# A change to a kernel

A Trainium2 kernel in raw Bass. Each change is traced through the code before it is run; then its result is given, and at the end why.

## The inputs

From the reference program:

~~~python
D_MODEL = 1024
BATCH = 1
SEQ = 1024
DEPTH = 1
GRID_W = 64
CTX_LEN = 256
D_MIX = D_MODEL
D_MLSTM = D_MIX // 2
D_CONV = D_MIX - D_MLSTM
M_HEADS = 4
V_DIM = D_MLSTM // M_HEADS
QK_DIM = V_DIM // 2
D_QK = M_HEADS * QK_DIM
N_GATES = 4 * M_HEADS
CHUNK = 128
CONV_WIDTH = 31
N_EXPERTS = 64
TOP_K = 8
D_EXPERT = D_MODEL // 4
D_SHARED = D_EXPERT
ROUTE_SCALE = 2.5
EXPERT_BLOCK = 128
EPS = 1e-6
IN_SPLITS = (D_QK, 2 * D_QK, 2 * D_QK + D_MLSTM, 2 * D_QK + 2 * D_MLSTM,
             2 * D_QK + 2 * D_MLSTM + N_GATES, 2 * D_QK + 2 * D_MLSTM + N_GATES + D_CONV)
D_IN = 2 * D_QK + 2 * D_MLSTM + N_GATES + 2 * D_CONV
CHUNK_2 = 64
LEFT_CHUNKS = 8
BAND = LEFT_CHUNKS + 1
ATTN_HEADS = 8
HEAD_DIM = 64
D_ATTN = ATTN_HEADS * HEAD_DIM
MAX_REL = 256
REL_FUTURE = CHUNK_2 - 1
N_REL = REL_FUTURE + MAX_REL + 1
D_SSM = D_MODEL // 2
SSM_GROUP = 16
SSM_GROUPS = D_SSM // SSM_GROUP
SSM_STATE = 64
STEP_MIN = 0.001
STEP_MAX = 0.1
N_BRANCH = 2
N_GROUPS = 4
TOP_K_2 = 2
def setup_inputs(seed=0):
    out = dict(first_inputs(seed))
    for name, value in second_inputs(seed + 1).items():
        if name != "x":
            out[name + "_2"] = value
    return out
def setup_inputs(seed=0):
    import zlib
    import numpy as np
    out = dict(_drawn_inputs(seed))
    spreads = {}
    factors = {'conv_ln_b': 2.819,
     'mix_norm_gain_2': 3.657,
     'b_gate_2': 8.0,
     'q_gain_2': 8.0,
     'k_gain_2': 5.985,
     'rel_bias_2': 5.44,
     'ssm_lambda_re_2': 64.0,
     'ssm_log_step_2': 18.887,
     'ssm_b_re_2': 31.728,
     'ssm_b_im_2': 24.624,
     'ssm_c_re_2': 28.848,
     'ssm_c_im_2': 24.952,
     'b_glu_2': 23.275,
     'group_bias_2': 46.705,
     'expert_bias_2': 33.413,
     'ssm_lambda_im_2': 6.289,
     'ffn_norm_gain_2': 4.721}
    for name, (base, spread) in spreads.items():
        noise = np.random.default_rng([zlib.crc32(name.encode()), seed]).standard_normal(out[name].shape)
        drawn = base * np.exp(spread * noise) if base else spread * noise
        out[name] = jnp.asarray(drawn.astype(out[name].dtype))
    for name, factor in factors.items():
        out[name] = (out[name] * factor).astype(out[name].dtype)
    return out
~~~

## The kernel

This version passes the check below. Parts that the changes do not touch are left out, as marked.

~~~python
import math
from contextlib import ExitStack
import concourse.bass as bass
from concourse import mybir
F32 = mybir.dt.float32
F32R = mybir.dt.float32r
I32 = mybir.dt.int32
ACT = mybir.ActivationFunctionType
ALU = mybir.AluOpType
AX_X = mybir.AxisListType.X
P = 128
D = 1024
KD = D // P
T = 1024
# ... lines 15 to 37 left out
        self.sem, self.n = nc.alloc_semaphore(name), 0
    def then(self, ins):
        self.n += 1
        return ins.then_inc(self.sem, 1)
# ... lines 42 to 51 left out
    sb = lambda name, shape, dt=F32: nc.alloc_sbuf_tensor(name, shape, dt)
    s.psum = nc.alloc_psum_tensor("psum", [P, 8 * 512], F32)
    s.bank = [s.psum[:, i * 512:(i + 1) * 512] for i in range(8)]
    s.ident = sb("ident", [P, P])
# ... lines 56 to 64 left out
    s.x_at = -(-nc.sbuf_base // 32) * 32
# ... lines 66 to 81 left out
def sem(s, name):
    s.sems.append(s.nc.alloc_semaphore(name))
    return s.sems[-1]
# ... lines 85 to 203 left out
        self.s, self.at, self.slots, self.part, self.gain_row = s, at, slots, part, gain_row
# ... lines 205 to 207 left out
    def load(self, pool):
        A, s = self.s.A, self.s
        src = A["w_ada"][0].rearrange("(h k p) n -> h p k n", p=P, h=2)
        for h in range(2):
            c0 = (2 + 3 * h) * D
            pool.dma_start(s.gpost[:, h, :], A["b_ada"][0:1, c0:c0 + D].to_broadcast([P, D])).then_inc(self.rows_in, 16)
        n_gain = 0
        for q in range(2 * self.TILES):
            j, kh = divmod(q, 2)
            if q >= 2:
                pool.wait_ge(self.ada_used, q - 1)
            c0 = 2 * D + j * 512
            pool.dma_start(self.slots[q % 2], src[kh][:, :, c0:c0 + 512]).then_inc(self.ada_in[q % 2], 16)
            if kh == 0 and (2 + j // 2) % 3 == 2:
                if n_gain:
                    pool.wait_ge(self.finished, n_gain if n_gain < 3 else self.TILES - 1)
                name = ("g_post_mix", "g_post_ffn")[n_gain // 2]
                pool.dma_start(self.gain_row[:, :], A[name][0:1, (j % 2) * 512:(j % 2) * 512 + 512].to_broadcast([P, 512])).then_inc(self.gain_in, 16)
                n_gain += 1
# ... lines 227 to 232 left out
        to = self.part[:, j % 2, :]
# ... lines 234 to 265 left out
def stage_norm(s, name, src, n_tiles, dst, gain, shift, loaded=None, rows_to=None, sums=None, keep=None):
# ... lines 267 to 273 left out
        normed, turned, moved_a, moved_v = (sem(s, f"{name}_{x}") for x in ("normed", "turned", "moved_a", "moved_v"))
# ... lines 275 to 342 left out
        turned, moved_a, moved_v, kept, src_kept, shift_set = (sem(s, f"{name}_{x}") for x in ("turned", "moved_a", "moved_v", "kept", "src_kept", "shift_set"))
# ... lines 344 to 427 left out
    for j, before in reversed(list(enumerate((8, 10, 12, 14, 16, 18, 42, 45)))):
# ... lines 429 to 436 left out
    for kind, _, _ in plan:
        count[kind in by_act] += 1
        place.append(count[kind in by_act])
# ... lines 440 to 442 left out
        w_in = A["w_in"][0].rearrange("(k p) n -> p k n", p=P)
# ... lines 444 to 460 left out
                def load(slot, c0, signal, to=0, n=512):
                    for k in range(0, KD, 4):
                        sp.dma_start(ring[:, slot, k:k + 4, to:to + n], w_in[:, k:k + 4, c0:c0 + n]).then_inc(signal, 16)
# ... lines 464 to 676 left out
    sb = lambda name, shape: s.mixer.enter_context(nc.sbuf_tensor(name, shape, F32))
# ... lines 678 to 694 left out
    s.E, s.EM, s.MX, s.EI, s.EN, s.WS, s.EA = (sb(n, [P, STEPS, 2, H1]) for n in ("E", "EM", "MX", "EI", "EN", "WS", "EA"))
    s.M = sb("M", [P, STEPS + 1, 2, H1])
    s.NMT = sb("NMT", [NCOL, P])
def stage_mlstm(s):
# ... lines 699 to 709 left out
    with nc.sbuf_tensor("neg_mask", [P, 2, P], F32) as neg_mask, \
# ... lines 711 to 720 left out
        with nc.Block() as block:
# ... lines 722 to 790 left out
            def _(act):
# ... lines 792 to 800 left out
                for u, (j, d, h) in enumerate(units):
# ... lines 802 to 804 left out
                    if v >= 0:
# ... lines 806 to 808 left out
                        act.activation(inter[:, v % 2, :], s.bank[2 + v % 2][:, 256:256 + W], ACT.Copy,
                                       scale=s.EI[:, j, d, h:h + 1]).then_inc(inter_ready, 1)
# ... lines 811 to 865 left out
def stage_mix(s):
    nc, A = s.nc, s.A
    N = 512
    with nc.sbuf_tensor("sqh", [P, NT, D_V], F32) as sqh, nc.sbuf_tensor("norm_g", [P, D_V], F32) as norm_g, \
# ... lines 870 to 872 left out
        h_ready, turned, moved_v, moved_a = (sem(s, f"x_{x}") for x in ("h_ready", "turned", "moved_v", "moved_a"))
        mean_done, centred, squared, var_done, y_inv, y_root, y_ready = (sem(s, f"x_{x}") for x in ("mean_done", "centred", "squared", "var_done", "y_inv", "y_root", "y_ready"))
# ... lines 875 to 959 left out
class Post:
    def __init__(self, s, name, y, post, stack, loaded=None, x_back=None):
# ... lines 962 to 964 left out
        self.ss = stack.enter_context(s.nc.sbuf_tensor(f"{name}_pss", [P, NT], F32))
        self.summed, self.inverted, self.rooted, self.scaled, self.x_summed = (
            sem(s, f"{name}_p_{x}") for x in ("summed", "inverted", "rooted", "scaled", "x_summed"))
        self.added = [sem(s, f"{name}_p_added_{x}") for x in ("v", "p")]
    def scalar(self, act, t):
        one = self.ss[:, t:t + 1]
# ... lines 971 to 986 left out
    def vector(self, dve, t):
        one = self.ss[:, t:t + 1]
# ... lines 989 to 999 left out
def stage_out(s, name, src_T, src_low, w_src, post, x_src=None, bias_src=None, src_high=None):
    nc = s.nc
    with ExitStack() as stack:
        sb = lambda n, shape: stack.enter_context(nc.sbuf_tensor(f"{name}_{n}", shape, F32))
        with nc.sbuf_tensor(f"{name}_w_low", [P, KD, D], F32) as w_low:
            pass
        w, w_high = sb("w", [P, KD, D]), sb("w_high", [P, KD, D])
# ... lines 1007 to 1012 left out
        w_in = [sem(s, f"{name}_w_in{i}") for i in range(KD // 2)]
# ... lines 1014 to 1017 left out
        R = lambda ap: ap.bitcast(F32R)
# ... lines 1019 to 1022 left out
        with nc.Block() as block:
            @block.sync
            def _(sp):
                src = w_src.rearrange("(k p) n -> p k n", p=P)
# ... lines 1027 to 1076 left out
            def _(dve):
                for k in range(0, KD, 2):
                    src_part(dve, k)
                    dve.wait_ge(w_cut, k // 2 + 1)
                    dve.tensor_tensor(R(w_low[:, k:k + 2, :]), w[:, k:k + 2, :], w_high[:, k:k + 2, :], ALU.subtract).then_inc(w_ready, 1)
# ... lines 1082 to 1085 left out
                for i in range(2 * NT):
                    t, n = divmod(i, 2)
                    dve.wait_ge(done, i + 1)
                    if inline and n == 0 and t >= SLOTS:
                        dve.wait_ge(inline.added[t % 2], (t - SLOTS) // 2 + 1)
                    cols = slice(n * 512, (n + 1) * 512)
                    other = b[:, cols] if bias_src is not None else s.x[:, t, cols]
                    to = y[:, t % SLOTS, cols] if post is not None else s.x[:, t, cols]
# ... lines 1094 to 1098 left out
class Moe:
    def __init__(self, s, name, E, K, F):
        self.name, self.E, self.K, self.F = name, E, K, F
        self.NB = T * K // P + E
        nc = s.nc
# ... lines 1104 to 1129 stand in the diff
    with nc.sbuf_tensor("w_router", [P, KD, E], F32) as w, nc.sbuf_tensor("b_router", [P, E], F32) as b, \
            nc.sbuf_tensor("score", [P, NT, E], F32) as score, nc.sbuf_tensor("biased", [P, NT, E], F32) as biased, \
            nc.sbuf_tensor("rest", [P, NT, E], F32) as rest, nc.sbuf_tensor("top", [P, NT, 8], F32) as top, \
            nc.sbuf_tensor("wsum", [P, NT], F32) as wsum:
        w_in, logits_done, scored = sem(s, "r_w_in"), sem(s, "r_logits_done"), sem(s, "r_scored")
        with nc.Block() as block:
            @block.sync
            def _(sp):
                sp.dma_start(w[:, :, :], A["w_router"][0].rearrange("(p k) e -> p k e", p=P)).then_inc(w_in, 16)
                sp.dma_start(b[:, :], A["b_router"][0:1, :].to_broadcast([P, E])).then_inc(w_in, 16)
                shared.load(sp)
            @block.tensor
            def _(pe):
                pe.wait_ge(w_in, 32)
# ... lines 1144 to 1149 left out
            def _(act):
                act.wait_ge(logits_done, 1)
                act.activation(score[:, :, :], s.bank[0][:, :].rearrange("p (t e) -> p t e", e=E), ACT.Sigmoid).then_inc(scored, 1)
            @block.vector
            def _(dve):
                c = s.dve_c
                dve.wait_ge(w_in, 32)
# ... lines 1157 to 1169 left out
def stage_dispatch(s, mo, gate, mask, start, idx_g, idx_s, row_w, side=None):
    nc = s.nc
    E, K, NB, name = mo.E, mo.K, mo.NB, mo.name
    with nc.sbuf_tensor(f"{name}_key", [P, NT, E], F32) as key, nc.sbuf_tensor(f"{name}_blocks", [P, E], F32) as blocks, \
            nc.sbuf_tensor(f"{name}_before", [P, NT + 1, E], F32) as before, nc.sbuf_tensor(f"{name}_ends", [P, E + 1], F32) as ends, \
            nc.sbuf_tensor(f"{name}_base", [P, E], F32) as base, nc.sbuf_tensor(f"{name}_keys", [P, NT, 8], F32) as keys, \
            nc.sbuf_tensor(f"{name}_dest", [P, NT, K], I32) as dest, nc.sbuf_tensor(f"{name}_pair", [P, NT, K, 3], F32) as pair, \
            nc.sbuf_tensor(f"{name}_hit", [P, E], F32) as hit, nc.sbuf_tensor(f"{name}_tok_i", [P, NT], I32) as tok_i, \
            nc.sbuf_tensor(f"{name}_empty_i", [P, P], I32) as empty_i, nc.sbuf_tensor(f"{name}_empty", [P, P, 3], F32) as empty, \
            nc.sbuf_tensor(f"{name}_back", [P, P, 3], F32) as back:
        ranks_done, keys_ready, empty_ready, table_set = (sem(s, f"{name}_{x}") for x in ("ranks_done", "keys_ready", "empty_ready", "table_set"))
        scattered, read_back, turned, iotas = (sem(s, f"{name}_{x}") for x in ("scattered", "read_back", "tab_turned", "iotas"))
        with nc.Block() as block:
            @block.gpsimd
# ... lines 1184 to 1190 stand in the diff
                    for k in range(K):
                        pool.indirect_dma_start(mo.table, bass.IndirectOffsetOnAxis(ap=dest[:, t, k:k + 1], axis=0),
                                                pair[:, t, k, :], None, bounds_check=NB * P - 1).then_inc(scattered, 16)
            @block.sync
            def _(sp):
                sp.wait_ge(empty_ready, 1)
                sp.dma_start(mo.table.rearrange("(b s) c -> b (s c)", s=P),
                             empty[0:NB, :, :].rearrange("b s c -> b (s c)")).then_inc(table_set, 16)
                for e in range(2):
                    mo.load(sp, e, e)
# ... lines 1201 to 1206 left out
            def _(pe):
                pe.matmul(s.bank[0][:, 0:NT * E], s.tri_le[:, :], mask[:, :, :].rearrange("p t e -> p (t e)"), start=True, stop=True)
                pe.matmul(s.bank[1][:, 0:NT * E], s.ones[:, :], mask[:, :, :].rearrange("p t e -> p (t e)"), start=True, stop=True).then_inc(ranks_done, 1)
# ... lines 1210 to 1212 left out
                for c in range(3):
                    last = pe.transpose(s.bank[2][:, c * P:c * P + NB], back[0:NB, :, c], s.ident[0:NB, 0:NB])
                last.then_inc(turned, 1)
            @block.scalar
            def _(act):
                if side:
                    side.scalar(act)
# ... lines 1220 to 1226 stand in the diff
                    for k in range(K):
                        c.then(dve.tensor_copy(pair[:, :, k, col], tok_i[:, :]))
                c.wait(dve)
                dve.tensor_copy(empty[:, :, 1], empty_i[:, :]).then_inc(empty_ready, 1)
                dve.wait_ge(ranks_done, 1)
                c.then(dve.memset(ends[:, 0:1], 0.0))
                c.then(dve.memset(blocks[:, :], 1.0))
                c.then(dve.memset(before[:, 0, :], 0.0))
                c.link(dve, dve.tensor_copy(before[:, 1:NT + 1, :], s.bank[1][:, 0:NT * E].rearrange("p (t e) -> p t e", t=NT)))
                for t in range(2, NT + 1):
                    c.link(dve, dve.tensor_tensor(before[:, t, :], before[:, t, :], before[:, t - 1, :], ALU.add))
# ... lines 1238 to 1252 left out
                    dve.sem_inc(keys_ready, 1)
                    if side and t in side.AFTER:
                        side.multiply(dve, side.AFTER.index(t))
                if side:
                    side.vector(dve)
# ... lines 1258 to 1266 stand in the diff
    E, F, NB, name = mo.E, mo.F, mo.NB, mo.name
    KF = F // P
    R = lambda ap: ap.bitcast(F32R)
    with ExitStack() as stack:
# ... lines 1271 to 1296 stand in the diff
            with eng.Fori(0, E // 4 - 1) as ep:
                end = None
                for b in range(4):
                    end = one(4 * ep + b, b, ep, False, end)
            end = None
            for b in range(4):
                end = one(E - 4 + b, b, E // 4 - 1, b == 3, end)
# ... lines 1304 to 1315 stand in the diff
                    pool.tensor_copy(ig_now[:, :], idx_g[:, bass.ds(g, 1)]).then_inc(ig_set, 1)
                    pool.wait_ge(ig_set, g + 1)
# ... lines 1318 to 1464 stand in the diff
                        cut(e + 1, (b + 1) % 4)
                    lo = first_block(dve, e) if lo is None else lo
                    hi = first_block(dve, e + 1)
# ... lines 1468 to 1478 stand in the diff
    def __init__(self, s, mo, buffers):
        tensor = lambda n, shape: buffers.enter_context(s.nc.sbuf_tensor(n, shape, F32))
        self.s, self.mo = s, mo
        self.ws, self.wsd = tensor("ws", [P, 2, KD, F1]), tensor("wsd", [P, self.KF, D])
        self.silu, self.hid, self.y = tensor("sh_silu", [P, 2, 512]), tensor("sh_hid", [P, self.KF, T]), tensor("sh_y", [P, self.Y, D])
        self.w_in, self.gu_done, self.silu_ready, self.hid_ready, self.down_done, self.moved = (
            sem(s, f"sh_{x}") for x in ("w_in", "gu_done", "silu_ready", "hid_ready", "down_done", "moved"))
        self.stored = [sem(s, f"sh_stored{i}") for i in range(self.Y)]
    def load(self, sp):
        A = self.s.A
        for i, n in enumerate(("ws_gate", "ws_up")):
            src = A[n][0].rearrange("(p k) f -> p k f", p=P)
            sp.dma_start(self.ws[:, i, :, :], src).then_inc(self.w_in, 16)
        sp.dma_start(self.wsd[:, :, :], A["ws_down"][0].rearrange("(k p) d -> p k d", p=P)).then_inc(self.w_in, 16)
    def store(self, sp):
        for t in range(NT):
            sp.wait_ge(self.moved, 2 * (t + 1))
            sp.dma_start(self.mo.acc[t * P:(t + 1) * P, :], self.y[:, t % self.Y, :]).then_inc(self.stored[t % self.Y], 16)
        for slot in range(self.Y):
            sp.wait_ge(self.stored[slot], 16 * NT // self.Y)
    def tensor(self, pe):
        s, KF = self.s, self.KF
        pe.wait_ge(self.w_in, 48)
        for i in range(2 * KF):
# ... lines 1503 to 1505 left out
            for g in range(2):
# ... lines 1507 to 1509 left out
                last.then_inc(self.gu_done, 1)
        for i in range(2 * NT):
# ... lines 1512 to 1519 left out
            last.then_inc(self.down_done, 1)
    def scalar(self, act):
        for i in range(2 * self.KF):
            act.wait_ge(self.gu_done, 2 * i + 1)
# ... lines 1524 to 1526 left out
    def multiply(self, dve, i):
        n, f = divmod(i, self.KF)
        dve.wait_ge(self.gu_done, 2 * i + 2)
# ... lines 1530 to 1532 left out
    def vector(self, dve):
        for i in range(2 * NT):
            t, n = divmod(i, 2)
            dve.wait_ge(self.down_done, i + 1)
# ... lines 1537 to 1539 left out
def ffn1(s):
    nc, A = s.nc, s.A
    mo = Moe(s, "moe1", E1, TOP1, F1)
    gain, shift = (lambda k: s.mod[:, 3, k, 0:1]), (lambda k: s.mod[:, 2, k, 0:1])
    x_kept = nc.dram_tensor("x1_kept", (T, D), F32, kind="Internal").ap()
    stage_norm_rows(s, "norm_f", s.hT, gain, shift, mo.rows, x_kept)
# ... lines 1546 to 1553 stand in the diff
            shared = Shared(s, mo, routing)
            stage_route1(s, mo, gate, mask, shared)
            stage_dispatch(s, mo, gate, mask, start, idx_g, idx_s, row_w, shared)
        stage_experts(s, mo, start, idx_g, idx_s, row_w)
    with ExitStack() as stack:
        acc = stack.enter_context(nc.sbuf_tensor("acc_tok", [P, NT, D], F32))
        acc_in = [sem(s, f"acc1_in{t}") for t in range(NT)]
        x_back = [sem(s, f"x1_back{t}") for t in range(NT)]
        post = Post(s, "post_f", acc, 1, stack, x_back=x_back)
        with nc.Block() as block:
            @block.sync
            def _(sp):
                for t in range(NT):
                    sp.dma_start(acc[:, t, :], mo.acc[t * P:(t + 1) * P, :]).then_inc(acc_in[t], 16)
# ... lines 1568 to 1590 left out
N_REL = FUTURE + MAX_REL + 1
REXT = P - 1 + KEYS
GRP, SG, SP_ = 32, 16, 64
GG = GRP // 2
# ... lines 1595 to 1600 left out
class RelativeBias:
    LO = P - 1 - FUTURE
    def __init__(self, s, stack):
        self.s = s
        self.ext = s.nc.dram_tensor("rel_ext", (H2, REXT + 1), F32, kind="Internal")
        self.tile = stack.enter_context(s.nc.sbuf_tensor("bias2", [P, H2, KEYS], F32))
        self.row = stack.enter_context(s.nc.sbuf_tensor("rext", [H2, REXT + 1], F32))
        self.rel_in, self.ext_ready, self.stored, self.loaded = (sem(s, f"b_{x}") for x in ("rel_in", "ext_ready", "stored", "loaded"))
    def load(self, sp):
        sp.dma_start(self.row[:, self.LO:self.LO + N_REL], self.s.A["rel_bias_2"][0]).then_inc(self.rel_in, 16)
    def spread(self, sp):
# ... lines 1612 to 1614 left out
        src = self.ext.ap()
# ... lines 1616 to 1618 left out
    def extend(self, dve):
        row, lo, hi = self.row, self.LO, self.LO + N_REL
# ... lines 1621 to 1627 left out
class SsmParameters:
    LRE, LIM, STEP, MAG, ANG, SH, CH, AR, AI, FR, FI, T0, T1, T2, M8, NR = range(16)
    def __init__(self, s, stack):
        self.s = s
        sb = lambda name, shape: stack.enter_context(s.nc.sbuf_tensor(name, shape, F32))
# ... lines 1633 to 1660 left out
    def load(self, sp):
        A = self.s.A
        sp.dma_start(self.lam[:, 0, :], A["ssm_lambda_re_2"][0].rearrange("(g two) p -> g (two p)", two=2)).then_inc(self.ins, 16)
        sp.dma_start(self.lam[:, 1, :], A["ssm_lambda_im_2"][0].rearrange("(g two) p -> g (two p)", two=2)).then_inc(self.ins, 16)
        sp.dma_start(self.step2[:, :], A["ssm_log_step_2"][0].rearrange("(g two) -> g two", two=2)).then_inc(self.ins, 16)
        for r, n in enumerate(("ssm_b_re_2", "ssm_b_im_2")):
            sp.dma_start(self.B[:, r, :, :], A[n][0].rearrange("(g two) p c -> (two p) g c", two=2)).then_inc(self.b_in, 16)
        for r, n in enumerate(("ssm_c_re_2", "ssm_c_im_2")):
            src = A[n][0].rearrange("(g two) c p -> g c two p", two=2)
            for g in range(GG):
                q = (g % 8) * SG
                sp.dma_start(self.X[q:q + SG, 2 * r + g // 8, :].rearrange("c (two p) -> c two p", two=2), src[g]).then_inc(self.c_in, 16)
# ... lines 1673 to 1714 left out
        for part in TWO_PI:
# ... lines 1716 to 1752 left out
        for _ in range(3):
# ... lines 1754 to 1760 left out
def stage_qkv(s, qT, kT, v_tok, q_tok, k_tok, bias, ssm):
# ... lines 1762 to 1764 left out
    with nc.sbuf_tensor("w2_ring", [P, 2, KD, 512], F32) as ring, nc.sbuf_tensor("qk_ss", [P, 2, NT * H2], F32) as ss:
        w_ready = [sem(s, f"a_w{i}") for i in range(3)]
        done, copied_v, copied_a, squared, inverted, rooted = (sem(s, f"a_{x}") for x in ("done", "copied_v", "copied_a", "squared", "inverted", "rooted"))
        normed, turned, moved_v, moved_a = (sem(s, f"a_{x}") for x in ("normed", "turned", "moved_v", "moved_a"))
# ... lines 1769 to 1870 left out
        scored, biased, maxed, exped, turned, moved, attended, taken = (sem(s, f"t_{x}") for x in ("scored", "biased", "maxed", "exped", "turned", "moved", "attended", "taken"))
# ... lines 1872 to 1966 left out
        sb = lambda name, shape: ctx.enter_context(nc.sbuf_tensor(name, shape, F32))
# ... lines 1968 to 1983 left out
        sb = lambda name, shape: ctx.enter_context(nc.sbuf_tensor(name, shape, F32))
# ... lines 1985 to 2072 left out
    V, WT, TM, EC, ES, MG, R, SP, dskip = (t[n] for n in ("V", "WT", "TM", "EC", "ES", "MG", "R", "SP", "dskip"))
# ... lines 2074 to 2082 left out
    loc_done, rotated, sp_ready, y_done, y_ready, gelu_ready = (sem(s, f"u_{x}") for x in ("loc_done", "rotated", "sp_ready", "y_done", "y_ready", "gelu_ready"))
# ... lines 2084 to 2208 left out
        sb = lambda name, shape: ctx.enter_context(nc.sbuf_tensor(name, shape, F32))
# ... lines 2210 to 2216 left out
        t["R"] = sb("ssm_R", [P, 2, GG, NCH])
        t["rot"] = sb("ssm_rot", [P, 512])
        stage_ssm(s, t, yT)
def stage_branches(s, yaT, ysT, mT):
    nc, A = s.nc, s.A
    with nc.sbuf_tensor("h_high", [P, KD, T], F32) as h_high, nc.sbuf_tensor("gw_high", [P, 2, KD, 2, P], F32) as w_high, \
            nc.sbuf_tensor("wb_ring", [P, 2, KD, P], F32) as wb, \
            nc.sbuf_tensor("branch_sig", [P, 2, 2, 512], F32) as sig, nc.sbuf_tensor("branch_tmp", [P, 2, 512], F32) as tmp:
        w, w_low = (x[:, 0:4, :].rearrange("p a n -> p (a n)").rearrange("p (q k b c) -> p q k b c", q=2, k=KD, b=2)
# ... lines 2226 to 2231 left out
        R = lambda ap: ap.bitcast(F32R)
        with nc.Block() as block:
# ... lines 2234 to 2243 left out
            def _(pe):
                for i in range(2 * KD):
# ... lines 2246 to 2258 left out
                    for b in range(2):
                        for k in range(KD):
                            if i == 0 and b == 0:
                                pe.wait_ge(h_low_ready, k + 1)
                            high, low = R(w_high[:, m % 2, k, b, :]), R(w_low[:, m % 2, k, b, :])
# ... lines 2264 to 2269 left out
            def _(act):
                def cut(m):
                    act.wait_ge(w_ready[m % 2], 48 * (m // 2 + 1))
                    if m >= 2:
                        act.wait_ge(merged, 2 * (m - 1))
                    act.activation(R(w_high[:, m % 2]), w[:, m % 2], ACT.Copy).then_inc(w_cut, 1)
# ... lines 2276 to 2310 left out
def stage_route2(s, mo, gate, mask):
    nc, A = s.nc, s.A
    NL = NG2 + E2
    with nc.sbuf_tensor("w_r2", [P, KD, NL], F32) as w, nc.sbuf_tensor("b_r2", [P, NL], F32) as b, \
# ... lines 2315 to 2319 left out
        w_in, logits_done, to_exp, exped = (sem(s, f"q_{x}") for x in ("w_in", "logits_done", "to_exp", "exped"))
        one = lambda x, n: x.rearrange("p (t o) -> p t o", o=1).to_broadcast([P, NT, n])
        with nc.Block() as block:
# ... lines 2323 to 2343 left out
            def _(dve):
# ... lines 2345 to 2382 left out
                L(dve.tensor_tensor(gate[:, :, :], gate[:, :, :], one(sums[:, 0, :], E2), ALU.mult))
def ffn2(s):
    nc, A = s.nc, s.A
    mo = Moe(s, "moe2", E2, TOP2, F2)
    v = VEC["ffn_norm_gain_2"]
    gain = lambda k: s.vec[:, v + k:v + k + 1]
    stage_norm_rows(s, "norm_g", s.hT, gain, None, mo.rows, mo.acc)
    out_stored = sem(s, "out_stored")
# ... lines 2391 to 2398 stand in the diff
            stage_dispatch(s, mo, gate, mask, start, idx_g, idx_s, row_w)
        stage_experts(s, mo, start, idx_g, idx_s, row_w)
    with nc.Block() as block:
        @block.sync
        def _(sp):
            sp.dma_start(s.out[0], mo.acc[0:T, :]).then_inc(out_stored, 16)
            sp.wait_ge(out_stored, 16)
def block2(s):
    nc, A = s.nc, s.A
    x_kept = nc.dram_tensor("x2_kept", (T, D), F32, kind="Internal").ap()
# ... lines 2409 to 2451 left out
~~~

## The check

Each version is built for the chip and then run in the instruction-level simulator with its race detector on. The run must end, and the outputs must be finite and agree with the reference within bounds. A version can fail by a data race, a semaphore race, a deadlock, NaN or inf, wrong values, a read of memory that it has not written, or a refusal by the build. The simulator fills memory that was never written with NaN and refuses most reads of bytes that still belong to an earlier tile.

## Change 1, to the kernel above

~~~diff
--- before.py
+++ after.py
@@ -1104,26 +1104,28 @@
         self.rows = nc.dram_tensor(f"{name}_rows", (T, D), F32, kind="Internal").ap()
         self.acc = nc.dram_tensor(f"{name}_acc", (T + P, D), F32, kind="Internal").ap()
         self.table = nc.dram_tensor(f"{name}_table", (self.NB * P, 3), F32, kind="Internal").ap()
-    N_LOAD, RAW, HIGH = 3, 4, 2
+    RAW, HIGH = 4, 2
     GATE, UP, DOWN = slice(0, 2048), slice(2048, 4096), slice(4096, 6144)
     def hold_weights(self, s, buffers, w_gate, w_up, w_down):
         self.buffers = buffers
-        self.raw, self.low = [], []
-        self.w_in = [sem(s, f"{self.name}_w_in{r}") for r in range(self.RAW)]
+        self.raw_at = -(-s.nc.sbuf_base // 32) * 32
+        self.raw = []
+        self.gu_in = [sem(s, f"{self.name}_gu_in{r}") for r in range(self.RAW)]
+        self.dn_in = [sem(s, f"{self.name}_dn_in{r}") for r in range(self.RAW)]
         self.sources = (w_gate, w_up, w_down)
         for r in range(2):
             self.add_slot(s, r)
     def add_slot(self, s, r):
-        with s.nc.sbuf_tensor(f"{self.name}_low{r}", [P, 6144], F32) as low:
-            pass
-        self.low.append(low)
         self.raw.append(self.buffers.enter_context(s.nc.sbuf_tensor(f"{self.name}_raw{r}", [P, 6144], F32)))
+    def load_gate_up(self, sp, e, r):
+        for part, src in zip((self.GATE, self.UP), self.sources):
+            sp.dma_start(self.raw[r][:, part], src[bass.ds(e, 1), :, :].rearrange("o (p k) f -> p (o k f)", p=P)).then_inc(self.gu_in[r], 16)
+    def load_down(self, sp, e, r):
+        sp.dma_start(self.raw[r][:, self.DOWN].rearrange("p (k d) -> p k d", d=D),
+                     self.sources[2][bass.ds(e, 1), :, :].rearrange("o (k p) d -> p (o k) d", p=P)).then_inc(self.dn_in[r], 16)
     def load(self, sp, e, r):
-        w_gate, w_up, w_down = self.sources
-        for part, src in ((self.GATE, w_gate), (self.UP, w_up)):
-            sp.dma_start(self.raw[r][:, part], src[bass.ds(e, 1), :, :].rearrange("o (p k) f -> p (o k f)", p=P)).then_inc(self.w_in[r], 16)
-        sp.dma_start(self.raw[r][:, self.DOWN].rearrange("p (k d) -> p k d", d=D),
-                     w_down[bass.ds(e, 1), :, :].rearrange("o (k p) d -> p (o k) d", p=P)).then_inc(self.w_in[r], 16)
+        self.load_gate_up(sp, e, r)
+        self.load_down(sp, e, r)
 def stage_route1(s, mo, gate, mask, shared):
     nc, A = s.nc, s.A
     E = mo.E
@@ -1184,7 +1186,8 @@
             def _(pool):
                 pool.iota(tok_i[:, :], pattern=[[P, NT]], base=0, channel_multiplier=1).then_inc(iotas, 1)
                 pool.iota(empty_i[:, :], pattern=[[1, P]], base=T, channel_multiplier=0).then_inc(iotas, 1)
-                pool.iota(idx_s[:, 0:1], pattern=[[0, 1]], base=T, channel_multiplier=1).then_inc(iotas, 1)
+                pool.iota(idx_s[:, 0:2], pattern=[[0, 2]], base=T, channel_multiplier=1).then_inc(iotas, 1)
+                pool.iota(idx_s[:, NB + 2:NB + 3], pattern=[[0, 1]], base=T, channel_multiplier=1).then_inc(iotas, 1)
                 pool.wait_ge(table_set, 16)
                 for t in range(NT):
                     pool.wait_ge(keys_ready, t + 1)
@@ -1220,7 +1223,7 @@
             @block.vector
             def _(dve):
                 c = s.dve_c
-                dve.wait_ge(iotas, 3)
+                dve.wait_ge(iotas, 4)
                 c.then(dve.memset(empty[:, :, 0], float(T)))
                 c.then(dve.memset(empty[:, :, 2], 0.0))
                 for col in range(2):
@@ -1258,9 +1261,9 @@
                 dve.wait_ge(turned, 1)
                 c.then(dve.memset(idx_g[:, NB:NB + 2], T))
                 c.then(dve.tensor_copy(idx_g[:, 0:NB], s.bank[2][:, 0:NB]))
-                c.then(dve.tensor_copy(idx_s[:, 1:NB + 1], s.bank[2][:, P:P + NB]))
-                c.then(dve.memset(row_w[:, 0:1], 0.0))
-                c.then(dve.tensor_copy(row_w[:, 1:NB + 1], s.bank[2][:, 2 * P:2 * P + NB]))
+                c.then(dve.tensor_copy(idx_s[:, 2:NB + 2], s.bank[2][:, P:P + NB]))
+                c.then(dve.memset(row_w[:, 0:2], 0.0))
+                c.then(dve.tensor_copy(row_w[:, 2:NB + 2], s.bank[2][:, 2 * P:2 * P + NB]))
                 c.wait(dve)
 def stage_experts(s, mo, start, idx_g, idx_s, row_w):
     nc = s.nc
@@ -1271,26 +1274,30 @@
         sb = lambda n, shape, dt=F32: stack.enter_context(nc.sbuf_tensor(f"{name}_{n}", shape, dt))
         for r in range(2, mo.RAW):
             mo.add_slot(s, r)
-        raw, low, w_in = mo.raw, mo.low, mo.w_in
-        high = [nc.alloc_sbuf_tensor_at(f"{name}_high{h}", [P, 6144], F32, offset=s.x_at + h * 6144 * 4) for h in range(mo.HIGH)]
-        xg, y_blk = sb("xg", [P, D]), sb("y_blk", [P, D])
+        raw, RAW = mo.raw, mo.RAW
+        low = nc.alloc_sbuf_tensor_at(f"{name}_low", [P, RAW * 6144], F32, offset=mo.raw_at)
+        high = nc.alloc_sbuf_tensor_at(f"{name}_high", [P, mo.HIGH * 4096], F32, offset=s.x_at)
+        high_down = nc.alloc_sbuf_tensor_at(f"{name}_high_down", [P, RAW * 2048], F32, offset=s.x_at + mo.HIGH * 4096 * 4)
+        xg = sb("xg", [P, D])
+        y_at = -(-nc.sbuf_base // 32) * 32
+        y_blk = [sb(f"y_blk{q}", [P, D]) for q in range(2)]
+        both_y_blk = nc.alloc_sbuf_tensor_at(f"{name}_both_y_blk", [P, 2 * D], F32, offset=y_at)
         xg_high, xg_low = sb("xg_high", [P, KD, P]), sb("xg_low", [P, KD, P])
         silu, hid = sb("silu", [P, F]), sb("hid", [P, F])
         hid_high, hid_low = sb("hid_high", [P, KF, P]), sb("hid_low", [P, KF, P])
-        ig_now, is_now = sb("ig_now", [P, 1], I32), sb("is_now", [P, 1], I32)
+        ig_now, is_now = sb("ig_now", [P, 1], I32), [sb(f"is_now{q}", [P, 1], I32) for q in range(2)]
         gathered, turned, xh_ready, xl_ready = (sem(s, f"{name}_{x}") for x in ("gathered", "turned", "xh_ready", "xl_ready"))
         gu_done, silu_ready, hid_ready, hid_turned = (sem(s, f"{name}_{x}") for x in ("gu_done", "silu_ready", "hid_ready", "hid_turned"))
-        hh_ready, hl_ready, down_done, y_ready, added = (sem(s, f"{name}_{x}") for x in ("hh_ready", "hl_ready", "down_done", "y_ready", "added"))
+        hh_ready, hl_ready, down_done, y_ready = (sem(s, f"{name}_{x}") for x in ("hh_ready", "hl_ready", "down_done", "y_ready"))
+        added = [sem(s, f"{name}_added{q}") for q in range(2)]
         w_high, w_low = sem(s, f"{name}_w_high"), sem(s, f"{name}_w_low")
-        ig_set, is_set, blank, y_zero, by_zero = (sem(s, f"{name}_{x}") for x in ("ig_set", "is_set", "blank", "y_zero", "by_zero"))
+        ig_set, is_set, blank, y_zero, banks_zero = (sem(s, f"{name}_{x}") for x in ("ig_set", "is_set", "blank", "y_zero", "banks_zero"))
         ig_seen, y_seen, w_seen = (sem(s, f"{name}_{x}") for x in ("ig_seen", "y_seen", "w_seen"))
         HEAD = 1
         bgu, bh, bx = s.bank[0], s.bank[2], s.bank[4:6]
         by = s.bank[6:8]
         both_y = s.psum[:, 6 * 512:8 * 512]
-        gate_up = lambda t, k: t[:, 0:4096].rearrange("p (u k f) -> p u k f", u=2, k=KD)[:, :, k, :]
-        down = lambda t, f, n: t[:, 4096 + f * D + n * 512:4096 + f * D + (n + 1) * 512]
-        PARTS = (mo.GATE, mo.UP, mo.DOWN)
+        of_k = lambda ap, k: ap.rearrange("p (u k f) -> p u k f", u=2, k=KD)[:, :, k, :]
         def first_block(eng, e):
             return eng.value_load(start[0:1, bass.ds(e, 1)], min_val=0, max_val=NB)
         def experts(eng, one):
@@ -1304,12 +1311,15 @@
         with nc.Block() as block:
             @block.sync
             def _(sp):
-                for e in range(2, mo.RAW):
+                for e in range(2, RAW):
                     mo.load(sp, e, e)
                 with sp.Fori(1, E // 4) as ep:
                     for b in range(4):
-                        sp.wait_ge(down_done, first_block(sp, 4 * ep + b - 3) + HEAD)
-                        mo.load(sp, 4 * ep + b, b)
+                        after = first_block(sp, 4 * ep + b - 3)
+                        sp.wait_ge(gu_done, after + HEAD)
+                        mo.load_gate_up(sp, 4 * ep + b, b)
+                        sp.wait_ge(down_done, after + 1 + HEAD)
+                        mo.load_down(sp, 4 * ep + b, b)
             @block.gpsimd
             def _(pool):
                 def gather(g):
@@ -1318,147 +1328,161 @@
                     pool.sem_inc(ig_seen, 1)
                     pool.indirect_dma_start(xg[:, :], None, mo.rows, bass.IndirectOffsetOnAxis(ap=ig_now[:, 0:1], axis=0),
                                             bounds_check=T - 1, oob_is_err=False).then_inc(gathered, 16)
-                def scatter(g):
-                    pool.wait_ge(added, 16 * (g + 1))
-                    pool.tensor_copy(is_now[:, :], idx_s[:, bass.ds(g, 1)]).then_inc(is_set, 1)
-                    pool.wait_ge(is_set, g + 1)
-                    pool.wait_ge(y_ready, g + 1)
+                def scatter(c, q, before, ready):
+                    pool.wait_ge(added[q], 16 * (before + 1 + q))
+                    pool.tensor_copy(is_now[q][:, :], idx_s[:, bass.ds(c, 1)]).then_inc(is_set, 1)
+                    pool.wait_ge(is_set, c + 1)
+                    pool.wait_ge(y_ready, ready)
                     pool.sem_inc(y_seen, 1)
-                    pool.indirect_dma_start(mo.acc, bass.IndirectOffsetOnAxis(ap=is_now[:, 0:1], axis=0), y_blk[:, :], None,
-                                            compute_op=ALU.add).then_inc(added, 16)
-                def one(g):
-                    scatter(g)
-                    pool.wait_ge(turned, 2 * (g + 2))
-                    pool.wait_ge(gathered, 16 * (g + 2))
-                    gather(g + 2)
-                def expert(e, b, ep, last, lo):
-                    lo = first_block(pool, e) if lo is None else lo
-                    hi = first_block(pool, e + 1)
-                    with pool.Fori(lo, hi) as g:
-                        one(g)
-                    return hi
+                    pool.indirect_dma_start(mo.acc, bass.IndirectOffsetOnAxis(ap=is_now[q][:, 0:1], axis=0), y_blk[q][:, :], None,
+                                            compute_op=ALU.add).then_inc(added[q], 16)
                 pool.memset(xg[:, :], 0.0).then_inc(blank, 1)
-                pool.memset(y_blk[:, :], 0.0).then_inc(y_zero, 1)
+                pool.memset(y_blk[0][:, :], 0.0).then_inc(y_zero, 1)
                 pool.wait_ge(blank, 1)
                 gather(0)
                 pool.wait_ge(y_zero, 1)
-                pool.dma_start(mo.acc[T:T + P, :], y_blk[:, :]).then_inc(added, 16)
+                pool.dma_start(mo.acc[T:T + 64, :], y_blk[0][0:64, :]).then_inc(added[0], 16)
+                for part in (64, 96):
+                    pool.dma_start(mo.acc[T + part:T + part + 32, :], y_blk[0][part:part + 32, :]).then_inc(added[1], 16)
                 pool.wait_ge(turned, 2)
                 pool.wait_ge(gathered, 16)
                 gather(1)
-                experts(pool, expert)
                 end = first_block(pool, E)
-                scatter(end)
-                pool.wait_ge(gathered, 16 * (end + 2))
-                pool.wait_ge(added, 16 * (end + 2))
+                pairs = end >> 1
+                with pool.Fori(0, pairs) as j:
+                    for q in range(2):
+                        g = 2 * j + q
+                        pool.wait_ge(turned, 2 * (g + 2))
+                        pool.wait_ge(gathered, 16 * (g + 2))
+                        gather(g + 2)
+                        scatter(g, q, j, g + 1)
+                scatter(2 * pairs, 0, pairs, 2 * pairs + 1)
+                scatter(2 * pairs + 1, 1, pairs, 2 * pairs + 2)
+                scatter(2 * pairs + 2, 0, pairs + 1, end + 2)
+                pool.wait_ge(gathered, 32 * (pairs + 1))
+                pool.wait_ge(added[0], 16 * (pairs + 3))
+                pool.wait_ge(added[1], 16 * (pairs + 3))
             @block.tensor
             def _(pe):
-                for counter in (gu_done, down_done):
+                slot_before = pe.alloc_register(f"{name}_slot_before")
+                for counter in (gu_done, down_done, hid_turned):
                     pe.sem_inc(counter, HEAD)
-                def turn(k):
-                    last = pe.transpose(bx[k // 4][:, (k % 4) * P:(k % 4 + 1) * P], xg[:, k * P:(k + 1) * P], s.ident[:, :])
-                    if k % 4 == 3:
-                        last.then_inc(turned, 1)
-                def one(g, r, h, e):
-                    w_hi, w_lo = high[h], low[r]
+                def turn():
+                    for k in range(KD):
+                        last = pe.transpose(bx[k // 4][:, (k % 4) * P:(k % 4 + 1) * P], xg[:, k * P:(k + 1) * P], s.ident[:, :])
+                        if k % 4 == 3:
+                            last.then_inc(turned, 1)
+                def down(g, r):
+                    pe.wait_ge(y_ready, g + 1)
+                    pe.wait_ge(hh_ready, g + 1)
+                    pe.wait_ge(hl_ready, g + 1)
+                    for f in range(KF):
+                        for n in range(2):
+                            w_hi = R(high_down[:, bass.ds(r * 2048 + (f * D + n * 512), 512)])
+                            w_lo = R(low[:, bass.ds(r * 6144 + (4096 + f * D + n * 512), 512)])
+                            pe.matmul(by[n][:, :], R(hid_high[:, f, :]), w_hi, start=(f == 0), stop=False)
+                            pe.matmul(by[n][:, :], R(hid_high[:, f, :]), w_lo, start=False, stop=False)
+                            last = pe.matmul(by[n][:, :], R(hid_low[:, f, :]), w_hi, start=False, stop=(f == KF - 1))
+                    last.then_inc(down_done, 1)
+                def one(g, b):
+                    w_hi, w_lo = high[:, (b % 2) * 4096:(b % 2 + 1) * 4096], low[:, b * 6144:b * 6144 + 4096]
+                    r = pe.snap(slot_before, min_val=0, max_val=RAW - 1)
                     pe.wait_ge(xh_ready, 2 * (g + 1))
                     pe.wait_ge(xl_ready, 2 * (g + 1))
                     to = bgu.rearrange("p (u f) -> p u f", u=2)
                     for k in range(KD):
                         x_hi, x_lo = R(xg_high[:, k, :]), R(xg_low[:, k, :])
-                        pe.matmul(to, x_hi, R(gate_up(w_hi, k)), start=(k == 0), stop=False)
-                        pe.matmul(to, x_hi, R(gate_up(w_lo, k)), start=False, stop=False)
-                        last = pe.matmul(to, x_lo, R(gate_up(w_hi, k)), start=False, stop=(k == KD - 1))
+                        pe.matmul(to, x_hi, R(of_k(w_hi, k)), start=(k == 0), stop=False)
+                        pe.matmul(to, x_hi, R(of_k(w_lo, k)), start=False, stop=False)
+                        last = pe.matmul(to, x_lo, R(of_k(w_hi, k)), start=False, stop=(k == KD - 1))
                     last.then_inc(gu_done, 1)
                     pe.wait_ge(gathered, 16 * (g + 2))
-                    for k in range(6):
-                        turn(k)
+                    turn()
+                    down(g, r)
                     pe.wait_ge(hid_ready, g + 1)
                     for f in range(KF):
                         last = pe.transpose(bh[:, f * P:(f + 1) * P], hid[:, f * P:(f + 1) * P], s.ident[:, :])
                     last.then_inc(hid_turned, 1)
-                    for k in range(6, KD):
-                        turn(k)
-                    pe.wait_ge(y_ready, g + 1)
-                    pe.wait_ge(w_low, 3 * e + 3)
-                    pe.wait_ge(hh_ready, g + 1)
-                    for f in range(KF):
-                        for n in range(2):
-                            pe.matmul(by[n][:, :], R(hid_high[:, f, :]), R(down(w_hi, f, n)), start=(f == 0), stop=False)
-                            pe.matmul(by[n][:, :], R(hid_high[:, f, :]), R(down(w_lo, f, n)), start=False, stop=False)
-                    pe.wait_ge(hl_ready, g + 1)
-                    for f in range(KF):
-                        for n in range(2):
-                            last = pe.matmul(by[n][:, :], R(hid_low[:, f, :]), R(down(w_hi, f, n)), start=False, stop=(f == KF - 1))
-                    last.then_inc(down_done, 1)
+                    pe.reg_mov(slot_before, b)
                 def expert(e, b, ep, last, lo):
                     lo = first_block(pe, e) if lo is None else lo
                     hi = first_block(pe, e + 1)
-                    pe.wait_ge(w_low, 3 * e + 2)
+                    pe.wait_ge(w_low, 3 * e + 3)
                     pe.sem_inc(w_seen, 1)
                     with pe.Fori(lo, hi) as g:
-                        one(g, b, b % mo.HIGH, e)
+                        one(g, b)
                     return hi
+                pe.reg_mov(slot_before, 0)
                 pe.wait_ge(gathered, 16)
-                for k in range(KD):
-                    turn(k)
+                turn()
                 experts(pe, expert)
+                down(first_block(pe, E), (E - 1) % RAW)
             @block.scalar
             def _(act):
-                def cut(e, r, ep, parts):
-                    act.wait_ge(w_in[r], 16 * mo.N_LOAD * (ep + 1))
-                    for part in parts:
-                        act.activation(R(high[r % mo.HIGH][:, part]), raw[r][:, part], ACT.Copy).then_inc(w_high, 1)
+                def cut(e, r, ep):
+                    act.wait_ge(mo.gu_in[r], 32 * (ep + 1))
+                    for part in (mo.GATE, mo.UP):
+                        at = (r % 2) * 4096 + part.start
+                        act.activation(R(high[:, at:at + 2048]), raw[r][:, part], ACT.Copy).then_inc(w_high, 1)
+                    act.wait_ge(mo.dn_in[r], 16 * (ep + 1))
+                    act.activation(R(high_down[:, r * 2048:(r + 1) * 2048]), raw[r][:, mo.DOWN], ACT.Copy).then_inc(w_high, 1)
                 def take(g, i):
                     act.wait_ge(turned, 2 * g + i + 1)
                     act.activation(R(xg_high[:, 4 * i:4 * i + 4, :]), bx[i].rearrange("p (k n) -> p k n", k=4), ACT.Copy).then_inc(xh_ready, 1)
                 def weigh(g):
                     act.wait_ge(down_done, g + HEAD)
-                    act.wait_ge(added, 16 * (g + 1))
-                    act.activation(y_blk[:, :], both_y, ACT.Copy, scale=row_w[:, bass.ds(g, 1)]).then_inc(y_ready, 1)
+                    act.wait_ge(added[0], 16 * ((g >> 1) + 1))
+                    act.wait_ge(added[1], 16 * (((g + 1) >> 1) + 1))
+                    act.activation(both_y_blk[:, bass.ds((g & 1) * D, D)], both_y, ACT.Copy, scale=row_w[:, bass.ds(g, 1)]).then_inc(y_ready, 1)
+                def take_hidden(g):
+                    act.wait_ge(hid_turned, g + HEAD)
+                    act.activation(R(hid_high[:, :, :]), bh[:, 0:F].rearrange("p (k n) -> p k n", k=KF), ACT.Copy).then_inc(hh_ready, 1)
                 def one(g):
                     weigh(g)
+                    take_hidden(g)
                     act.wait_ge(gu_done, g + 1 + HEAD)
                     act.activation(silu[:, :], bgu[:, 0:F], ACT.Silu).then_inc(silu_ready, 1)
                     take(g + 1, 0)
-                    act.wait_ge(hid_turned, g + 1)
-                    act.activation(R(hid_high[:, :, :]), bh[:, 0:F].rearrange("p (k n) -> p k n", k=KF), ACT.Copy).then_inc(hh_ready, 1)
                     take(g + 1, 1)
                 def expert(e, b, ep, last, lo):
-                    r, er = (b + 1) % 4, ep + (b == 3)
                     if not last:
-                        cut(e + 1, r, er, PARTS[0:2])
+                        cut(e + 1, (b + 1) % 4, ep + (b == 3))
                     lo = first_block(act, e) if lo is None else lo
-                    if not last:
-                        act.wait_ge(down_done, lo + HEAD)
-                        cut(e + 1, r, er, PARTS[2:3])
                     hi = first_block(act, e + 1)
                     with act.Fori(lo, hi) as g:
                         one(g)
                     return hi
                 s.act_c.link(act, act.activation(silu[:, 0:P], s.ident[:, :], ACT.Silu))
-                cut(0, 0, 0, PARTS)
+                cut(0, 0, 0)
                 take(0, 0)
                 take(0, 1)
-                act.wait_ge(by_zero, 1)
+                act.wait_ge(banks_zero, 2)
+                act.wait_ge(y_zero, 1)
                 experts(act, expert)
-                weigh(first_block(act, E))
+                end = first_block(act, E)
+                weigh(end)
+                take_hidden(end)
+                weigh(end + 1)
             @block.vector
             def _(dve):
                 def cut(e, r):
-                    for i, part in enumerate(PARTS):
+                    for i, part in enumerate((mo.GATE, mo.UP, mo.DOWN)):
+                        at = r * 6144 + part.start
+                        hi = high_down[:, r * 2048:(r + 1) * 2048] if i == 2 else high[:, (r % 2) * 4096 + part.start:(r % 2) * 4096 + part.stop]
                         dve.wait_ge(w_high, 3 * e + i + 1)
-                        dve.tensor_tensor(R(low[r][:, part]), raw[r][:, part], high[r % mo.HIGH][:, part], ALU.subtract).then_inc(w_low, 1)
+                        dve.tensor_tensor(R(low[:, at:at + 2048]), raw[r][:, part], hi, ALU.subtract).then_inc(w_low, 1)
                 def take(g, i):
                     dve.wait_ge(xh_ready, 2 * g + i + 1)
                     k = slice(4 * i, 4 * i + 4)
                     dve.tensor_tensor(R(xg_low[:, k, :]), bx[i].rearrange("p (k n) -> p k n", k=4), xg_high[:, k, :], ALU.subtract).then_inc(xl_ready, 1)
+                def take_hidden(g):
+                    dve.wait_ge(hh_ready, g + 1)
+                    dve.tensor_tensor(R(hid_low[:, :, :]), bh[:, 0:F].rearrange("p (k n) -> p k n", k=KF), hid_high[:, :, :], ALU.subtract).then_inc(hl_ready, 1)
                 def one(g):
+                    take_hidden(g)
                     dve.wait_ge(silu_ready, g + 1)
                     dve.tensor_tensor(hid[:, :], bgu[:, F:2 * F], silu[:, :], ALU.mult).then_inc(hid_ready, 1)
                     take(g + 1, 0)
-                    dve.wait_ge(hh_ready, g + 1)
-                    dve.tensor_tensor(R(hid_low[:, :, :]), bh[:, 0:F].rearrange("p (k n) -> p k n", k=KF), hid_high[:, :, :], ALU.subtract).then_inc(hl_ready, 1)
                     take(g + 1, 1)
                 def expert(e, b, ep, last, lo):
                     if not last:
@@ -1468,11 +1492,13 @@
                     with dve.Fori(lo, hi) as g:
                         one(g)
                     return hi
-                dve.memset(both_y, 0.0).then_inc(by_zero, 1)
+                dve.memset(both_y, 0.0).then_inc(banks_zero, 1)
+                dve.memset(bh, 0.0).then_inc(banks_zero, 1)
                 cut(0, 0)
                 take(0, 0)
                 take(0, 1)
                 experts(dve, expert)
+                take_hidden(first_block(dve, E))
 class Shared:
     KF, Y = F1 // P, 4
     AFTER = (2, 4, 5, 6)
@@ -1546,8 +1572,8 @@
     with ExitStack() as tables:
         tab = lambda name, shape, dt: tables.enter_context(nc.sbuf_tensor(name, shape, dt))
         start = tab("start1", [P, mo.E + 1], I32)
-        idx_g, idx_s = tab("idx_g1", [P, mo.NB + 2], I32), tab("idx_s1", [P, mo.NB + 1], I32)
-        row_w = tab("row_w1", [P, mo.NB + 1], F32)
+        idx_g, idx_s = tab("idx_g1", [P, mo.NB + 2], I32), tab("idx_s1", [P, mo.NB + 3], I32)
+        row_w = tab("row_w1", [P, mo.NB + 2], F32)
         mo.hold_weights(s, tables, A["we_gate"][0], A["we_up"][0], A["we_down"][0])
         with ExitStack() as routing:
             gate, mask = (routing.enter_context(nc.sbuf_tensor(n, [P, NT, mo.E], F32)) for n in ("gate1", "mask1"))
@@ -2391,8 +2417,8 @@
     with ExitStack() as tables:
         tab = lambda name, shape, dt: tables.enter_context(nc.sbuf_tensor(name, shape, dt))
         start = tab("start2", [P, mo.E + 1], I32)
-        idx_g, idx_s = tab("idx_g2", [P, mo.NB + 2], I32), tab("idx_s2", [P, mo.NB + 1], I32)
-        row_w = tab("row_w2", [P, mo.NB + 1], F32)
+        idx_g, idx_s = tab("idx_g2", [P, mo.NB + 2], I32), tab("idx_s2", [P, mo.NB + 3], I32)
+        row_w = tab("row_w2", [P, mo.NB + 2], F32)
         mo.hold_weights(s, tables, A["w_e_gate_2"][0], A["w_e_up_2"][0], A["w_e_down_2"][0])
         with nc.sbuf_tensor("gate2", [P, NT, mo.E], F32) as gate, nc.sbuf_tensor("mask2", [P, NT, mo.E], F32) as mask:
             stage_route2(s, mo, gate, mask)
~~~

### Trace

1. Diff in order.
- `Moe`: `w_in` splits into `gu_in[r]` and `dn_in[r]`. `raw_at` is recorded, and `load` becomes `load_gate_up` plus `load_down`.
- Dispatch: `idx_s` columns 0, 1 and NB+2 come from iota, and `iotas` goes 3→4. Table columns of `idx_s` and `row_w` shift to 2.
- `stage_experts` buffers: one `low` over raw, `high` (2×4096), `high_down` (4×2048), two `y_blk` plus alias `both_y_blk`, two `is_now`, `added[0..1]`.
- Sync: gate/up reload waits on `gu_done`, down reload on `down_done`.
- Pool: loop over pairs, two scatters in flight, a three-part clear of the spare rows.
- PE: `down(g)` handles the previous block, with the slot in a register; `hid_turned` gets HEAD.
- ACT and DVE: `take_hidden` moves to the front, and bank 2 is zeroed.
- Tables: `idx_s` NB+3, `row_w` NB+2.

2. Do the aliases line up? raw0 and raw1 start at `raw_at`, each 6144*4 = 24576 bytes, a multiple of 32. The routing buffers close before raw2 and raw3 are added, so the four are contiguous and `low` offset `r * 6144` equals `raw[r]`. `y_at` is taken just before the two 4096-byte `y_blk`, so `both_y_blk` matches them. `high` plus `high_down` is 32768+32768 = 65536 bytes from `x_at`, against 49152 before. What lies behind `s.x` is left out, so the extra 16 KiB cannot be settled from the printed lines.

3. Pipeline indices. `down(g)` multiplies the hidden of block g-1. `weigh(g)` waits `down_done >= g+1`; with HEAD that means downs 0..g-1, the last holding block g-2. `row_w[:, g]` holds block g-2, so they agree. `weigh(0)` sees banks cleared by DVE (`banks_zero` 2). `down(0)` uses zeros from `bh` and slot 0, whose weights exist by `w_low >= 3`.

4. Tail. For end=5, pairs=2: the loop scatters 0..3, then 4, 5, 6 with ready 5, 6, 7; `weigh` runs 0..6, so 7 increments exist. Gathers reach 5, and PE iteration 4 needs `gathered` 96, which is six gathers. For end=4: scatters 4, 5, 6 with ready 5, 6, 6, and the last repeats `y_blk[0]` into block 4's rows, an empty block or the NB+2 column, both spare rows. Column end+2 ≤ NB+2 fits. Final `added[0]`: 1+pairs+2; `added[1]`: 2+pairs+1; both equal pairs+3.

5. Can it deadlock? `weigh(g)` needs scatter g-2, issued in pool iteration g-2 after gather g, which needs `turned` 2g, given by PE iteration g-2. `down(g)` needs `weigh(g)` and `take_hidden(g)`, which needs `hid_turned` g+1: HEAD plus iterations 0..g-1. No cycle appears.

6. Weight reuse. Sync waits `gu_done >= after+1`, so all blocks of expert e-4 have finished gate/up before its slot is reloaded. `down_done >= after+2` covers `down(after)`, which reads block after-1, the last of e-4. Could ACT's `cut(e+1)` overwrite `high` before DVE subtracts for e-1? `memset(blocks[:, :], 1.0)` suggests at least one block per expert, and PE waits `w_low >= 3*e+3` before it. That chain orders them, subject to the unseen block count.

7. Hidden buffers. `hid_high` for g+1 follows `weigh(g+1)`, so `down(g)` has ended. `bh` is rewritten by PE after `hl_ready >= g+1`. `hid` is rewritten after `hh_ready >= g+2`, which follows the transposes. `bgu` is protected by `hid_ready`. These close.

8. The clear of the spare rows. Pool issues:
`dma_start(mo.acc[T:T + 64, :], y_blk[0][0:64, :])` on `added[0]`, then two more, rows 64..95 and 96..127 of `y_blk[0]`, both on `added[1]` with no wait between. So `added[1]` goes 0→32 with two DMAs in flight.
ACT `weigh(0)` waits `added[0] >= 16*((0>>1)+1)` = 16 and `added[1] >= 16*((1>>1)+1)` = 16, then writes `both_y_blk[:, 0:D]`, all 128 partitions of `y_blk[0]`. Is the third DMA's read finished? `added[1] >= 16` can pass after only one of them, or on a mix of both. The Trainium skill's DMA page warns exactly of this: with two DMAs in flight on one semaphore, an intermediate multiple of 16 does not show that either has landed.

9. Does another line order that read before `weigh(0)`? ACT's earlier waits are `turned` 1 and 2 (gather 0, issued before the clears), `banks_zero`, `y_zero` (before the clears) and the weight loads. `down_done >= 1` is met by HEAD. Nothing carries the third DMA to ACT. The value written is zero over zero, so the numbers do not change, but the accesses are unordered.

10. Same clear against scatter 0: `scatter(0, 0, 0, 1)` waits `added[0] >= 16` and `y_ready >= 1`. Column 0 addresses T+p for all 128 partitions, including rows T+96..T+127 that the third DMA writes.

11. Scatter against scatter. `scatter(c)` waits only `added[q]` of its own parity. `weigh(c)` assures at most c-2 and c-3. Take c=1: it needs `added[1] >= 32` (the clears) and `y_ready >= 2`; `weigh(1)` asks `added[0] >= 16`, so scatter 0 may be in flight. Both columns 0 and 1 address T+p with `compute_op=ALU.add`. A middle pair of blocks from neighbouring experts can share a token, since each token goes to several experts. The skill's DMA page says an accumulating DMA beside another access to the same bytes loses an addition and needs a wait on the earlier semaphore. The removed `pool.wait_ge(added, 16 * (g + 1))` gave that order; no new line does.

12. Weighing. The counts, tail and pipeline hold. Steps 8, 9 and 11 leave unordered accesses in `y_blk[0]` and `mo.acc`, starting at the first weigh and first scatters, independent of routing. The semaphore itself is ambiguous at 16 too, so a semaphore-race report is the second candidate. If the detector treats one queue's DMAs as ordered, step 11 would escape it, yet step 8 is across engines. The forecast is a data race met at the start of the expert stage.

Verdict before the run: it fails with a data race (chance of passing: 30 in 100).

### Result

The version failed with a semaphore race.

~~~text
SemaphoreRace: Activation (I-18497) waits for semaphore $157 moe1_added1 >= 16, which can be met by Pool (I-6562) (incremented it to 16) and also by Pool (I-6563) (incremented it to 32): on hardware the wait may pass after either.
~~~

## Trying a fix

Step 8 found it: `weigh(0)` is the Activation wait on `moe1_added1 >= 16`, and the two unordered clears are Pool's I-6562 and I-6563. The repair must order them, keep the later one off `y_blk[0]`, and order the scatters of step 11.

~~~diff
--- before.py
+++ after.py
@@ -1331,4 +1331,5 @@
                 def scatter(c, q, before, ready):
                     pool.wait_ge(added[q], 16 * (before + 1 + q))
+                    pool.wait_ge(added[1 - q], 16 * (before + 2))
                     pool.tensor_copy(is_now[q][:, :], idx_s[:, bass.ds(c, 1)]).then_inc(is_set, 1)
                     pool.wait_ge(is_set, c + 1)
@@ -1338,11 +1339,13 @@
                                             compute_op=ALU.add).then_inc(added[q], 16)
                 pool.memset(xg[:, :], 0.0).then_inc(blank, 1)
-                pool.memset(y_blk[0][:, :], 0.0).then_inc(y_zero, 1)
+                for q in range(2):
+                    pool.memset(y_blk[q][:, :], 0.0).then_inc(y_zero, 1)
                 pool.wait_ge(blank, 1)
                 gather(0)
-                pool.wait_ge(y_zero, 1)
+                pool.wait_ge(y_zero, 2)
                 pool.dma_start(mo.acc[T:T + 64, :], y_blk[0][0:64, :]).then_inc(added[0], 16)
-                for part in (64, 96):
-                    pool.dma_start(mo.acc[T + part:T + part + 32, :], y_blk[0][part:part + 32, :]).then_inc(added[1], 16)
+                pool.dma_start(mo.acc[T + 64:T + 96, :], y_blk[0][64:96, :]).then_inc(added[1], 16)
+                pool.wait_ge(added[1], 16)
+                pool.dma_start(mo.acc[T + 96:T + 128, :], y_blk[1][96:128, :]).then_inc(added[1], 16)
                 pool.wait_ge(turned, 2)
                 pool.wait_ge(gathered, 16)
@@ -1458,5 +1461,5 @@
                 take(0, 1)
                 act.wait_ge(banks_zero, 2)
-                act.wait_ge(y_zero, 1)
+                act.wait_ge(y_zero, 2)
                 experts(act, expert)
                 end = first_block(act, E)
~~~

The count of 16 now belongs to the clear from `y_blk[0]` alone; the increment to 32 follows it and reads `y_blk[1]`, which `weigh(1)` overwrites only after 32. The wait `16 * (before + 2)` counts every earlier scatter of the other parity, in the loop and in the tail, so accumulates no longer overlap and no cycle appears. The final counts stand. The main risk is a second fault behind this one, such as the unseen 16 KiB after `s.x`. Chance of passing: 77 in 100.

The patched version read memory that it had not written, or went out of bounds.

~~~text
RuntimeError: Attempt to read data for sbuf tensor moe1_y_blk0 (id: 133) accessed memory that's potentially conflicting with
  - moe1_both_y_blk_6414 (line 1284, 
~~~

### A second try, on top of the first

The report on `added[1]` is gone, and a second fault that it hid now shows. The new message, cut after line 1284, refuses a read of `moe1_y_blk0` because its bytes conflict with `moe1_both_y_blk`. The likely read is scatter 0. `weigh(0)` writes the first D columns of `both_y_blk`, a separate tensor placed by offset at `y_at` over the two `y_blk` tensors, and `scatter` then reads the same bytes as `y_blk[0]`. The bytes belong to the tensor that wrote them last, so the read through the other name is refused. Agreement of the addresses, settled in step 2, does not help. One tensor has to serve writer and reader, with `y_blk` as two slices of it. The printed uses of `raw`, `low`, `high` and `high_down` each read the name that wrote the bytes, so they stay.

~~~diff
--- before.py
+++ after.py
@@ -1280,7 +1280,6 @@
         high_down = nc.alloc_sbuf_tensor_at(f"{name}_high_down", [P, RAW * 2048], F32, offset=s.x_at + mo.HIGH * 4096 * 4)
         xg = sb("xg", [P, D])
-        y_at = -(-nc.sbuf_base // 32) * 32
-        y_blk = [sb(f"y_blk{q}", [P, D]) for q in range(2)]
-        both_y_blk = nc.alloc_sbuf_tensor_at(f"{name}_both_y_blk", [P, 2 * D], F32, offset=y_at)
+        both_y_blk = sb("y_blk", [P, 2 * D])
+        y_blk = [both_y_blk[:, q * D:(q + 1) * D] for q in range(2)]
         xg_high, xg_low = sb("xg_high", [P, KD, P]), sb("xg_low", [P, KD, P])
         silu, hid = sb("silu", [P, F]), sb("hid", [P, F])
~~~

Memset, clear, weigh and scatter now name one tensor of 8192 bytes per partition, the same space as the two before, so no byte changes owner between write and read. The slices keep the halves apart, and the waits of the first patch still guard each half. Slicing a slice is already done with `s.bank`. What remains is a later fault: the space behind `s.x`, or an order in the weight slots that the run had not reached. Chance of passing: 80 in 100.

The patched version passed the check.

The run confirms the patched waits and the single `y_blk` tensor together; the first patch also ran without the second, but no run tested a single hunk of the first patch, or the second patch, alone, and the patched version was not run on a chip. The first patch cures the ambiguous wait and orders the accumulates. It gives up two scatters in flight but keeps the two halves of `y_blk`. The second patch only quiets the simulator's refusal: the two names already covered the same bytes, so on a chip the scatter would have read what `weigh` wrote. "keep the later one off `y_blk[0]`" is needed only while `weigh(0)` waits for 16; a first wait for 32 would also cover that read. Nor is it so that the repair "must order them": such a wait counts both clears and would end the ambiguity with the two left unordered.

## Why change 1 failed

The rule for the first fault comes from the message: the count waited for must not be reachable by either of two unordered increments. The skill's DMA page says the same of two DMAs in flight on one semaphore. Before the change the rows were cleared by one DMA on a single `added`, so the first wait had one increment to count, and every scatter waited for the one before.

The second run showed another rule: the simulator refuses most reads under one tensor's name of bytes written under another, even where the addresses agree. The single `y_blk` tensor protected these lines before.

On a chip the wait could pass early, but this pair alone would not change the output: `both_y` and `row_w` column 0 are zero, so zero is written over zero, and `mo.acc` rows from T are not results. A separate fault could do harm: `scatter(c)` does not wait for `scatter(c - 1)`, and overlapping accumulates on one row lose additions by the same skill page. No run showed that. The patched wait on `added[1 - q]` removes it.

The trace in hindsight. Step 8 found the right lines and the right counts. Step 12 went wrong in its ranking: it put "a semaphore-race report" second and forecast a data race, assuming that the unordered read of `y_blk[0]` would be reported before the ambiguous wait. That was not checked, while the printed code made the ambiguity certain.

Step 2 settled that the addresses of `both_y_blk` and `y_blk` match, but did not ask which tensor owns the bytes when `scatter` reads what `weigh` wrote. The check's own description, which says that the simulator refuses "most reads of bytes that still belong to an earlier tile", was the warning. The first run stopped before that read, and the second showed it.

Step 11 names a further fault: neighbouring scatters against each other. Its counts are right, and no run shows it. The patched version does not have it, since each later scatter waits for its predecessor. Step 8's reading of the waits and step 9's remark that the values would not change also hold.

To carry over. When a change splits one DMA's work into several DMAs on one semaphore, list each increment with the first wait that follows: if two unordered increments can both bring about the waited value, the wait is a semaphore race, even where the bytes involved are harmless. When a serial semaphore is split by parity, check also that accumulates of opposite parity cannot touch the same rows, or that a wait orders them. When a tensor is laid over others by offset, check that each read uses the name that wrote the bytes, not only that the addresses agree.
